# A change to a kernel

A Trainium2 kernel in Tile. Each change is traced through the code before it is run; then its result is given, and at the end why.

## The inputs

From the reference program:

~~~python
D_MODEL = 1024
BATCH = 1
SEQ = 1024
DEPTH = 1
N_MIXERS = 4
QBLOCK = 128
NORM_EPS = 1e-6
NEG_BIG = -1e30
F32 = jnp.float32
DA_HEADS = 8
DA_HEAD_DIM = 64
DA_IN_WIDTH = 3 * DA_HEADS * 2 * DA_HEAD_DIM
NSA_HEADS = 16
NSA_KV_GROUPS = 2
NSA_HEAD_DIM = 64
NSA_QBLOCK = 64
CMP_BLOCK = 32
CMP_STRIDE = 16
CMP_HIDDEN = 256
SEL_BLOCK = 64
N_SELECT = 8
WINDOW = 512
NSA_IN_WIDTH = NSA_HEADS * NSA_HEAD_DIM + 6 * NSA_KV_GROUPS * NSA_HEAD_DIM + 3 * NSA_HEADS
GDN_HEADS = 8
GDN_HEAD_DIM = 128
GDN_CHUNK = 64
GDN_IN_WIDTH = 4 * GDN_HEADS * GDN_HEAD_DIM + 2 * GDN_HEADS
CONV_WIDTH = 4
LRU_WIDTH = D_MODEL
LRU_BLOCKS = 4
LRU_C = 8.0
N_GROUPS = 4
EXPERTS_PER_GROUP = 4
N_EXPERTS = N_GROUPS * EXPERTS_PER_GROUP
TOP_K_IN_GROUP = 2
D_EXPERT = 512
kernel_name = 'hybrid_interleaved_diffattn_nsa_gdn_rglru_hmoe'
~~~

The reference program's inputs, by name, type and shape:

~~~text
x: float32 [1, 1024, 1024]
norm_mix: float32 [1, 1024]
norm_ffn: float32 [1, 1024]
da_w_in: float32 [1, 1024, 3072]
da_q_norm: float32 [1, 64]
da_k_norm: float32 [1, 64]
da_lambda_q1: float32 [1, 64]
da_lambda_k1: float32 [1, 64]
da_lambda_q2: float32 [1, 64]
da_lambda_k2: float32 [1, 64]
da_subln: float32 [1, 128]
da_w_out: float32 [1, 1024, 1024]
nsa_w_in: float32 [0, 1024, 1840]
nsa_q_norm: float32 [0, 64]
nsa_k_norm: float32 [0, 3, 64]
nsa_cmp_pos: float32 [0, 2, 32, 64]
nsa_cmp_w1: float32 [0, 2, 2048, 256]
nsa_cmp_w2: float32 [0, 2, 256, 64]
nsa_w_out: float32 [0, 1024, 1024]
gdn_w_in: float32 [0, 1024, 4112]
gdn_conv_w: float32 [0, 4, 3072]
gdn_a_log: float32 [0, 8]
gdn_dt_bias: float32 [0, 8]
gdn_out_norm: float32 [0, 128]
gdn_w_out: float32 [0, 1024, 1024]
lru_w_in: float32 [0, 1024, 2048]
lru_conv_w: float32 [0, 4, 1024]
lru_conv_b: float32 [0, 1024]
lru_w_a: float32 [0, 4, 256, 256]
lru_b_a: float32 [0, 1024]
lru_w_x: float32 [0, 4, 256, 256]
lru_b_x: float32 [0, 1024]
lru_lambda: float32 [0, 1024]
lru_w_out: float32 [0, 1024, 1024]
moe_w_group: float32 [1, 1024, 4]
moe_b_group: float32 [1, 4]
moe_w_router: float32 [1, 1024, 16]
moe_b_router: float32 [1, 16]
moe_w_gate: float32 [1, 16, 1024, 512]
moe_w_up: float32 [1, 16, 1024, 512]
moe_w_down: float32 [1, 16, 512, 1024]
~~~

## The kernel

This version passes the check below. Parts that the changes do not touch are left out, as marked.

~~~python
from contextlib import ExitStack
import concourse.bass as bass
import concourse.tile as tile
from concourse import mybir
from concourse._compat import with_exitstack
F32 = mybir.dt.float32
F32R = mybir.dt.float32r
BF = mybir.dt.bfloat16
I32 = mybir.dt.int32
AF = mybir.ActivationFunctionType
OP = mybir.AluOpType
AX = mybir.AxisListType
PSUM = bass.MemoryType.PSUM
DRAM = bass.MemoryType.DRAM
T = 1024
D = 1024
H = 8
NT = T // 128
NK = D // 128
LAMBDA_INIT = 0.2
EPS = 1e-6
NE = 16
FE = 512
CAP = 140
REM = CAP - 128
XW = D + NE
RSQRT_MAGIC = 0x5F3759DF
@with_exitstack
def trunk_layer_kernel(ctx, tc, a, out):
    nc = tc.nc
    vec, act, pool, pe, sp = nc.vector, nc.scalar, nc.gpsimd, nc.tensor, nc.sync
    ctx.enter_context(tc.manual_schedule())
    cst = ctx.enter_context(tc.tile_pool(name="cst", bufs=1))
    dram = ctx.enter_context(tc.tile_pool(name="dram", bufs=1, space=DRAM))
# ... lines 35 to 37 left out
    def rsqrt(src, n, pl, tag, eng=None, bufs=2):
# ... lines 39 to 41 left out
        eng.tensor_scalar(y.bitcast(I32), src.bitcast(I32), -0.5, float(RSQRT_MAGIC), op0=OP.mult, op1=OP.add)
        for _ in range(3):
            eng.tensor_mul(u, y, y)
            if eng is pool:
                eng.tensor_mul(u, u, src)
                eng.tensor_scalar(u, u, -0.5, 1.5, op0=OP.mult, op1=OP.add)
                eng.tensor_mul(y, y, u)
            else:
                eng.scalar_tensor_tensor(u, u, -0.5, src, op0=OP.mult, op1=OP.mult)
                eng.scalar_tensor_tensor(y, u, 1.5, y, op0=OP.add, op1=OP.mult)
        return y
    def rsqrt_half(h):
        t = rt.tile([128, 2], F32, name="rs_h")
        y, u = t[:, 0:1], t[:, 1:2]
        vec.tensor_scalar(y.bitcast(I32), h.bitcast(I32), -0.5, float(RSQRT_MAGIC - (1 << 22) - (1 << 30)),
                          op0=OP.mult, op1=OP.add)
        for _ in range(3):
            vec.scalar_tensor_tensor(u, y, h, y, op0=OP.mult, op1=OP.mult)
            vec.scalar_tensor_tensor(y, u, 1.5, y, op0=OP.add, op1=OP.mult)
        return y
    ident = cst.tile([128, 128], F32, name="ident")
    pool.memset(ident, 0.0)
    pool.affine_select(ident, ident, pattern=[[1, 128]], compare_op=OP.not_equal, fill=1.0,
# ... lines 65 to 70 stand in the diff
    wp = ctx.enter_context(tc.tile_pool(name="wp", bufs=11))
    def big_tile(shape, dt, name, apart=False):
        return big.tile(shape, dt, name=name, tag="b8x" if apart else "b8", bufs=2 if apart else 6)
    def w_tile(shape, dt, name):
        return wp.tile(shape, dt, name=name, tag="w")
    rt = ctx.enter_context(tc.tile_pool(name="rt", bufs=1))
    wr = rt.tile([128, NK, 20], F32, name="wr")
    b20 = rt.tile([128, 20], F32, name="b20")
    gcol = rt.tile([128, NK], F32, name="gcol")
    ramp = rt.tile([128, 4], F32, name="ramp")
    before = rt.tile([128, 128], BF, name="before")
    ones = rt.tile([128, 128], BF, name="ones")
    slot1 = rt.tile([128, CAP], BF, name="slot1")
    iota16 = rt.tile([128, NE], F32, name="iota16")
    tokp = rt.tile([128, NT, 4], BF, name="tokp")
    dump = rt.tile([128, 2], F32, name="dump")
    rmask = rt.tile([128, 4], F32, name="rmask")
    thr = rt.tile([128, 8], F32, name="thr")
    rank1 = rt.tile([128, NT, NE], F32, name="rank1")
# ... lines 90 to 96 stand in the diff
        with nc.allow_non_contiguous_dma(reason="small vectors"):
            sp.dma_start(gcol, a["norm_ffn"].rearrange("o (c p) -> p (o c)", p=128))
            sp.dma_start(wr[:, :, 0:4], a["moe_w_group"].rearrange("o (c p) g -> p (o c) g", p=128))
            sp.dma_start(wr[:, :, 4:20], a["moe_w_router"].rearrange("o (c p) g -> p (o c) g", p=128))
            for n, lo, k in (("moe_b_group", 0, 4), ("moe_b_router", 4, 16)):
                sp.dma_start(b20[:, lo:lo + k], bass.AP(tensor=a[n].tensor, offset=a[n].offset,
                                                          ap=[[0, 128], [1, k]]))
        pool.tensor_mul(wr, wr, gcol[:, :, None].to_broadcast([128, NK, 20]))
# ... lines 105 to 107 left out
        pool.iota(iota16, pattern=[[1, NE]], base=0, channel_multiplier=0, **imp)
        pool.iota(slot1, pattern=[[1, CAP]], base=1, channel_multiplier=0, **imp)
        pool.iota(dump[:, 0:1], pattern=[[0, 1]], base=T, channel_multiplier=1, **imp)
        pool.iota(dump[:, 1:2], pattern=[[0, 1]], base=-T, channel_multiplier=-1, **imp)
        pool.memset(ones, 1.0)
        pool.affine_select(before, ones, pattern=[[1, 128]], compare_op=OP.is_gt, fill=0.0,
                           base=0, channel_multiplier=-1)
        pool.memset(rmask, 1.0)
        pool.affine_select(rmask, rmask, pattern=[[-REM, 4]], compare_op=OP.is_ge, fill=0.0,
                           base=0, channel_multiplier=1)
        pool.affine_select(rmask, rmask, pattern=[[REM, 4]], compare_op=OP.is_ge, fill=0.0,
                           base=REM - 1, channel_multiplier=-1)
        pool.iota(tokp[:, :, 0], pattern=[[1, NT]], base=0, channel_multiplier=0, **imp)
        pool.iota(tokp[:, :, 1], pattern=[[0, NT]], base=0, channel_multiplier=1, **imp)
        pool.memset(tokp[:, :, 2:4], 1.0)
# ... lines 123 to 128 stand in the diff
            vec.tensor_scalar(pm[:, e * 128:e * 128 + 128], slot1[:, :128], rank1[:, t, e:e + 1], None,
                              op0=OP.is_equal)
        def rem():
            vec.tensor_tensor(pm[:, NE * 128:].rearrange("p (b j s) -> p b j s", b=4, j=4),
                              slot1[:, None, None, 128:].to_broadcast([128, 4, 4, REM]),
# ... lines 134 to 149 stand in the diff
            return
        for r in parts:
            es = slice(r[0], r[-1] + 1)
# ... lines 153 to 162 stand in the diff
            u = rt.tile([128, 2, NE], F32, name="ixs", bufs=2)
            tok, d = u[:p, 0, :n], u[:p, 1, :n]
            vec.scalar_tensor_tensor(tok, src[:p, :, 0], 128.0, src[:p, :, 1], op0=OP.mult, op1=OP.add)
            vec.tensor_scalar(d, src[:p, :, 2], dump[:p, 1:2], dump[:p, 0:1], op0=OP.mult, op1=OP.add)
            vec.tensor_add(sidx[:p, lo:lo + n], tok, d)
    hT = {}
    es_ps, es_att = ExitStack(), ExitStack()
    psS = es_ps.enter_context(tc.tile_pool(name="psS", bufs=2, space=PSUM))
    psQ = es_ps.enter_context(tc.tile_pool(name="psQ", bufs=1, space=PSUM))
    att = es_att.enter_context(tc.tile_pool(name="att", bufs=1))
    bias = att.tile([128, T], F32, name="bias")
    pool.iota(bias, pattern=[[1, T]], base=-(T - 128), channel_multiplier=-1,
              allow_small_or_imprecise_dtypes=True)
    pool.affine_select(bias, bias, pattern=[[-1, T]], compare_op=OP.is_ge, fill=-1e30,
                       base=T - 128, channel_multiplier=1)
    W = {}
    WC = ((0, 3), (3, 6), (6, 8))
    def load_w(h):
        for j, (c0, c1) in enumerate(WC):
            if j < 2:
                r = w_tile([128, 3, 384], F32, "wraw")
            else:
                r = att.tile([128, 2, 384], F32, name="wraw2")
            for c in range(c0, c1):
                sp.dma_start(r[:, c - c0].rearrange("p (s e) -> p s e", s=3), w_in[:, c, :, h, :])
            W["r", h, j] = r
    def split_w(h, c):
        j = c // 3
        if c % 3 == 0:
            W["H", h, j] = w_tile([128, 3, 384], F32R, "wH")
            W["L", h, j] = w_tile([128, 3, 384], F32R, "wL")
# ... lines 194 to 196 left out
        vec.scalar_tensor_tensor(wl, r, g, f(wh), op0=OP.mult, op1=OP.subtract)
    xt, RX = {}, {}
    def load_x(t):
        xt[t] = w_tile([128, D], F32, "xraw")
        sp.dma_start(xt[t], xin[t])
    def norm_x(tiles, eng):
        n = len(tiles)
        ss = att.tile([128, 2], F32, name="ssx", bufs=2)[:, :n]
        for i, t in enumerate(tiles):
            sq = att.tile([128, D], F32, name="sqx", tag="pdT", bufs=2)
            act.activation(sq, xt[t], AF.Square, accum_out=ss[:, i:i + 1])
        eng.tensor_scalar(ss, ss, 1.0 / D, EPS, op0=OP.mult, op1=OP.add)
        r = rsqrt(ss, n, att, f"x{n}", eng, 8)
        for i, t in enumerate(tiles):
            RX[t] = r[:, i:i + 1]
    def transpose_x(t):
        x = xt[t]
        hT[t] = big_tile([128, 2, NK, 128], F32R, "hT", t < 2)
        both = []
        if t % 2 and t < 4:
            p8 = psS.tile([128, NK, 128], F32, name="tp8", tag="sc")
        for g in range(2):
            ps = p8[:, 4 * g:4 * g + 4] if t % 2 and t < 4 else psQ.tile([128, 4, 128], F32, name="tp", bufs=2)
# ... lines 220 to 222 left out
            both.append((ps, hT[t][:, 0, 4 * g:4 * g + 4], hT[t][:, 1, 4 * g:4 * g + 4]))
        for ps, hh, hl in both:
            act.activation(hh, ps, AF.Copy)
        for ps, hh, hl in both:
            vec.tensor_sub(hl, ps, f(hh))
    gm8 = att.tile([NK, 128], F32, name="gm8")
    sp.dma_start(gm8, a["norm_mix"].rearrange("o (c p) -> (o c) p", p=128))
# ... lines 230 to 235 left out
    for al in ALS:
        for c in range(2):
            other = slice(64 * (1 - c), 64 * (2 - c))
            vec.tensor_scalar(al[other, c], ident[other, None, :].to_broadcast([64, 2, 128]), 0.0, None, op0=OP.mult)
    QK, SS = {}, {}
    LEAD = 4
    def qkv(h, t, part):
        if part == 0:
            if h == 0 and t < LEAD and t % 2:
                qkv.ps = psQ.tile([128, 384], F32, name="qkv", tag="po", bufs=1)
            elif (8 * h + t >= LEAD and (t - LEAD) % NT in (0, 2)):
                qkv.ps = psS.tile([128, 384], F32, name="qkv", tag="sc")
            else:
                qkv.ps = psQ.tile([128, 384], F32, name="qkv", tag="qkv", bufs=1)
        ps = qkv.ps
        for c in range(4 * part, 4 * part + 4):
# ... lines 252 to 254 left out
        if part == 1:
            rs = RX[t]
# ... lines 257 to 263 left out
            act.activation(v[:, 0], ps[:, 256:], AF.Copy, scale=rs)
            act.activation(qk.rearrange("p a b -> p (a b)"), ps[:, :256], AF.Copy, scale=rs)
            vec.scalar_tensor_tensor(v[:, 1], ps[:, 256:], rs, f(v[:, 0]), op0=OP.mult, op1=OP.subtract)
            sq = att.tile([128, 4, 64], F32, name="sqk")
            act.activation(sq.rearrange("p a b -> p (a b)"), qk.rearrange("p a b -> p (a b)"), AF.Square)
            vec.tensor_reduce(SS[h, t // 2][:, t % 2], sq, axis=AX.X, op=OP.add)
            act.activation(vb, f(v[:, 0]), AF.Copy)
    QN = {}
    def qk_norm(h, p):
        ss = SS.pop((h, p)).rearrange("p a b -> p (a b)")
        pool.tensor_scalar(ss, ss, 1.0 / 64, EPS, op0=OP.mult, op1=OP.add)
        rs = rsqrt(ss, 8, att, "qk")
        qk = QK.pop((h, p))
        qn = att.tile([128, 2, 4, 64], F32, name="qn")
        QN[h, p] = qn
        pool.tensor_mul(qn.rearrange("p j a b -> p (j a) b"), qk.rearrange("p j a b -> p (j a) b"),
                        rs[:, :, None].to_broadcast([128, 8, 64]))
    def qk_transpose(h, p):
        qn = QN.pop((h, p))
        if p == 0:
            KM[h] = att.tile([128, 2, T], F32R, name="KM")
# ... lines 285 to 287 left out
        k, q = (psQ.tile([128, 2, 128], F32, name="tp", bufs=2) for _ in range(2))
# ... lines 289 to 294 left out
        half = slice(0, 64), slice(64, 128)
        def kmt(part, c):
            return km[part, c, 2 * p * 128:(2 * p + 2) * 128].rearrange("p (j n) -> p j n", j=2)
        for c, (a, b) in enumerate((half, half[::-1])):
            act.activation(kmt(a, c), k[a], AF.Copy)
        for c, (a, b) in enumerate((half, half[::-1])):
            act.activation(ahp[a, c], q[a], AF.Copy, scale=gq[a, 0:1])
        for c, (a, b) in enumerate((half, half[::-1])):
            vec.tensor_sub(kmt(b, c), k[a], f(kmt(a, c)))
        for c, (a, b) in enumerate((half, half[::-1])):
            vec.scalar_tensor_tensor(alp[a, c], q[a], gq[a, 0:1], f(ahp[a, c]), op0=OP.mult, op1=OP.subtract)
            act.activation(ahp[b, c], f(ahp[a, c]), AF.Copy)
    S, SC, PDT, OU, SM = {}, {}, {}, {}, {}
    def scores(h, t):
# ... lines 309 to 311 left out
        st = [att.tile([128, T], F32, name=f"st{c}", bufs=2 - c) for c in range(2)]
        S[h, t] = st[0]
        if h not in SM:
            SM[h] = att.tile([128, NT, 4], F32, name="sm", bufs=2)
# ... lines 316 to 318 left out
        for c in range(2):
# ... lines 320 to 323 left out
            for k in range(n):
                ks = slice(k * wc, (k + 1) * wc)
# ... lines 326 to 328 left out
    def biased(h, t, c):
        st, sm, nm, tiles, n, wc, w = SC[h, t]
        sv = st[c][:, :w].rearrange("p (n w) -> p n w", n=n)
        bv = bias[:, T - w:].rearrange("p (n w) -> p n w", n=n)
        vec.tensor_tensor_reduce(sv, tiles[c][:, :n, :wc], bv, -1.0, 3e38, OP.add, OP.min, nm[:, c:c + 1])
# ... lines 334 to 355 left out
    def pv(h, t):
# ... lines 357 to 362 left out
        ps = psQ.tile([128, 2, 128], F32, name="po", bufs=1)
# ... lines 364 to 375 left out
        vec.tensor_reduce(o, ps.rearrange("p a b -> p b a"), axis=AX.X, op=OP.add)
# ... lines 377 to 379 left out
    def o_norm(h):
        ou, sso = OU[h]
        sm = SM.pop(h)
        e = att.tile([128, 2, NT], F32, name="epso")
        pool.tensor_mul(e[:, 0], sm[:, :, 0], sm[:, :, 0])
        pool.tensor_scalar(e[:, 0], e[:, 0], EPS, None, op0=OP.mult)
        pool.tensor_scalar(e[:, 1], sso, 1.0 / 128, None, op0=OP.mult)
        pool.tensor_add(e[:, 0], e[:, 0], e[:, 1])
        r = rsqrt(e[:, 0], NT, att, "o")
        for g in range(2):
            pool.tensor_mul(ou[g], ou[g], r[:, 4 * g:4 * g + 4, None].to_broadcast([128, 4, 128]))
    def o_transpose(h):
        ou, sso = OU.pop(h)
        oT = att.tile([128, T], F32, name="oT")
        for g in range(2):
            ps = psQ.tile([128, 4, 128], F32, name="tp", bufs=2)
# ... lines 396 to 400 left out
        if h < H - 2:
            sp.dma_start(o_dram[h], oT)
    wo, ot, xr, ORAW = {}, {}, {}, {}
    w_out = a["da_w_out"].rearrange("o (c p) d -> p (o c) d", p=128)
    o_view = o_dram.rearrange("h e t -> e h t")
    def load_gain():
        R["gain"] = w_tile([128, D], F32, "gffn")
        g = a["norm_ffn"]
        sp.dma_start(R["gain"], bass.AP(tensor=g.tensor, offset=g.offset, ap=[[0, 128], [1, D]]))
    def load_wout(k):
        wo["r", k] = w_tile([128, 2, 512], F32, "woraw")
        c, d = 2 * (k % 4), 512 * (k // 4)
        sp.dma_start(wo["r", k], w_out[:, c:c + 2, d:d + 512])
    def split_wout(k):
        wo[k] = big_tile([128, 2, 2, 512], F32R, "wo", k < 2)
        r = wo.pop(("r", k))
        act.activation(wo[k][:, 0], r, AF.Copy)
        (pool if k == NK - 1 else vec).tensor_sub(wo[k][:, 1], r, f(wo[k][:, 0]))
    def load_o(t):
        ORAW[t] = att.tile([128, H - 2, 128], F32, name="oraw")
        sp.dma_start(ORAW[t], o_view[:, :H - 2, t * 128:(t + 1) * 128])
    def load_res(t):
        xr[t] = w_tile([128, D], F32, "xres")
        sp.dma_start(xr[t], xin[t])
    def prep_o(t):
        oh = w_tile([128, H, 128], F32R, "oH")
        r = ORAW.pop(t)
        ol = w_tile([128, H, 128], F32R, "oL")
        for dst, src in ((slice(0, H - 2), r), (slice(H - 2, H - 1), ON[H - 2][:, None, t * 128:(t + 1) * 128])):
            act.activation(oh[:, dst], src, AF.Copy)
            vec.tensor_sub(ol[:, dst], src, f(oh[:, dst]))
        ot[t] = oh, ol
    def o_norm1(t):
# ... lines 434 to 437 left out
        pool.tensor_scalar(e[:, 0:1], e[:, 0:1], EPS, None, op0=OP.mult)
        pool.tensor_scalar(e[:, 1:2], sso[:, t:t + 1], 1.0 / 128, None, op0=OP.mult)
        pool.tensor_add(e[:, 0:1], e[:, 0:1], e[:, 1:2])
        r = rsqrt(e[:, 0:1], 1, att, "o1")
        o = ou[t // 4][:, t % 4]
        pool.tensor_scalar(o, o, r, None, op0=OP.mult)
    def o_transpose1(t):
        ou, sso = OU[H - 1]
        oh, ol = ot[t]
        ps = psQ.tile([128, 4, 128], F32, name="tp", bufs=2)
        pe.transpose(ps[:, 0], ou[t // 4][:, t % 4], ident)
        act.activation(oh[:, H - 1], ps[:, 0], AF.Copy, scale=sub08)
        vec.scalar_tensor_tensor(ol[:, H - 1], ps[:, 0], sub08, f(oh[:, H - 1]),
                                 op0=OP.mult, op1=OP.subtract)
    def out_proj(t, half, c0=0, c1=NK):
        if c0 == 0:
            if t < 4 or half == 0:
                out_proj.ps = psQ.tile([128, 512], F32, name="op", tag="qkv", bufs=1)
            else:
                out_proj.ps = psS.tile([128, 512], F32, name="op", tag="sc")
        ps = out_proj.ps
        oh, ol = ot[t]
        hs = slice(512 * half, 512 * half + 512)
        for c in range(c0, c1):
            for o, w in ((oh, 0), (oh, 1), (ol, 0)):
                pe.matmul(ps, lhsT=o[:, c], rhs=wo[4 * half + c // 2][:, w, c % 2],
                          start=(c == 0 and o is oh and w == 0), stop=(c == NK - 1 and o is ol))
        if c1 == NK:
            vec.tensor_add(xr[t][:, hs], ps, xr[t][:, hs])
    R = {}
    def square(t, half=None):
        if t not in R:
            R[t] = w_tile([128, XW], F32, "xn"), rt.tile([128, 2], F32, name="ss2", bufs=2)
        xn, ss = R[t]
        cs, k = (slice(0, D), 0) if half is None else (slice(512 * half, 512 * half + 512), half)
        junk = xn[:, cs] if half is None else R["T", t][0][:, 4:].rearrange("p a b -> p (a b)")
        act.activation(junk, xr[t][:, cs], AF.Square, accum_out=ss[:, k:k + 1])
    def residual(t):
        ot.pop(t)
        x2 = xr[t]
        sp.dma_start(out[t * 128:(t + 1) * 128], x2)
        if t == 0:
            sp.dma_start(out[T:], x2)
        square(t)
        xn, ss = R[t]
        pool.tensor_scalar(ss[:, 0:1], ss[:, 0:1], 1.0 / D, EPS, op0=OP.mult, op1=OP.add)
        R[t] = xn, rsqrt(ss[:, 0:1], 1, rt, "x2")
    def times_gain(t, x, q, scale=None):
        dst = R[t][0][:, :D].rearrange("p (c q) -> p q c", q=128)[:, q]
        src, gain = (y.rearrange("p (q c) -> p q c", c=NK)[:, q] for y in (x, R["gain"]))
        if scale is None:
            vec.tensor_mul(dst, src, gain)
        else:
            vec.scalar_tensor_tensor(dst, src, scale, gain, op0=OP.mult, op1=OP.mult)
    def route_x(t, halves=(0, 1)):
        if 0 in halves:
            if t < 5:
                xT = att.tile([128, NK, 128], F32, name="x2T", tag="pdT", bufs=2)
            else:
                xT = w_tile([128, NK, 128], F32, "x2T")
            R["T", t] = xT, psS.tile([128, NK, 128], F32, name="tp8", tag="sc")
        xT, ps = R["T", t]
        for k in range(4 * halves[0], 4 * halves[-1] + 4):
            pe.transpose(ps[:, k], xr[t][:, k * 128:(k + 1) * 128], ident)
        for g in halves:
            act.activation(xT[:, 4 * g:4 * g + 4], ps[:, 4 * g:4 * g + 4], AF.Copy)
    def logits(t, c0=0, c1=NK):
        if c0 == 0:
            R["l", t] = psQ.tile([128, 32], F32, name="lg", tag="tp", bufs=2)
        for c in range(c0, c1):
            pe.matmul(R["l", t][:, :20], lhsT=R["T", t][0][:, c], rhs=wr[:, c], start=(c == 0), stop=(c == NK - 1))
    fill = []
    class Interleaved:
        def __getattr__(self, name):
            def call(*args, **kw):
                r = getattr(nc.vector, name)(*args, **kw)
                if fill:
                    fill.pop(0)()
                return r
            return call
    def flush():
        while fill:
            fill.pop(0)()
    def route(t):
        if t >= 0:
            logits(t)
            route_b(t)
        flush()
    iv = Interleaved()
    def others_of(eq, name):
        w = rt.tile([128, 5], F32, name=name, bufs=2)
        iv.tensor_tensor_reduce(w[:, :4], eq, ramp, 1.0, 0.0, OP.mult, OP.max, w[:, 4:5])
        iv.tensor_scalar(w[:, :4], w[:, :4], w[:, 4:5], -1e30, op0=OP.not_equal, op1=OP.mult)
        return w[:, :4]
    def route_b(t):
        xn, rs = R[t]
        x2, ps = xr.pop(t), R.pop(("l", t))
        R.pop(("T", t))
        lg = rt.tile([128, 20], F32, name="lg", bufs=2)
        iv.scalar_tensor_tensor(lg, ps[:, :20], rs, b20, op0=OP.mult, op1=OP.add)
# ... lines 538 to 543 stand in the diff
        lm = rt.tile([128, 4, 4], F32, name="lm", bufs=2)
        m8 = rt.tile([128, 8], F32, name="m8", bufs=2)
        i8 = rt.tile([128, 8], mybir.dt.uint32, name="i8", bufs=2)
        i2 = rt.tile([128, 2], F32, name="i2", bufs=2)
        k = rt.tile([128, 2, NE], F32, name="k16", bufs=2)
        o1, c2 = k[:, 0], k[:, 1]
        sel = rt.tile([128, NE], BF, name="sel", bufs=2)
        iv.tensor_reduce(s[:, 0:1], lg[:, :4], axis=AX.X, op=OP.max, negate=True)
        act.activation(e4, lg[:, :4], AF.Exp, bias=s[:, 0:1], accum_out=s[:, 1:2])
        iv.tensor_scalar(eq, lg[:, :4], s[:, 0:1], 0.0, op0=OP.add, op1=OP.is_equal)
        out_g = others_of(eq, "og")
        iv.tensor_tensor(lm, lg[:, 4:].rearrange("p (g e) -> p g e", g=4),
                         out_g[:, :, None].to_broadcast([128, 4, 4]), op=OP.add)
        lm = lm.rearrange("p g e -> p (g e)")
        iv.max(m8, lm)
        iv.max_index(i8, m8, lm)
        act.activation(s[:, 4:5], m8[:, 0:1], AF.Exp, scale=-1.0, bias=m8[:, 1:2])
# ... lines 561 to 576 stand in the diff
        ps = psQ.tile([128, 32], F32, name="rk", tag="tp", bufs=2)
        pe.matmul(ps[:, :16], lhsT=before, rhs=sv, start=True, stop=True)
        pe.matmul(ps[:, 16:], lhsT=ones, rhs=sv, start=True, stop=True)
        r = rt.tile([128, NE], F32, name="rk1", bufs=2)
        vec.tensor_add(r, ps[:, :16], cnt1)
        vec.tensor_mul(rank1[:, t], r, sv)
        vec.tensor_add(cnt1, ps[:, 16:], cnt1)
        R["pm", t], todo = index_masks(t)
        fill.extend(todo)
    def route_i(t, part=None, tag="po"):
        index_add(t, R["pm", t], psQ, tag, t == 0, part, 2 if tag == "tp" else 1)
    def load_params():
        load_params.lqk = lqk = w_tile([128, 4, 64], F32, "lqk")
        with nc.allow_non_contiguous_dma(reason="small vectors"):
            for i, n in enumerate(("da_lambda_q1", "da_lambda_k1", "da_lambda_q2", "da_lambda_k2")):
                sp.dma_start(lqk[:, i], bass.AP(tensor=a[n].tensor, offset=a[n].offset, ap=[[0, 128], [1, 64]]))
            for i, n in enumerate(("da_q_norm", "da_k_norm")):
                for s in range(2):
                    sp.dma_start(gq[64 * s:64 * s + 64, i:i + 1], a[n].rearrange("o d -> d o"))
            sp.dma_start(sub08, a["da_subln"].rearrange("o d -> d o"))
    def lambda_and_gains():
        ld = att.tile([128, 2], F32, name="ld")
        lqk = load_params.lqk
        lj = w_tile([128, 64], F32, "lj")
        for i in range(2):
            vec.tensor_tensor_reduce(lj, lqk[:, 2 * i], lqk[:, 2 * i + 1], 1.0, 0.0, OP.mult, OP.add, ld[:, i:i + 1])
        act.activation(ld, ld, AF.Exp)
        vec.scalar_tensor_tensor(nlam, ld[:, 1:2], -LAMBDA_INIT, ld[:, 0:1], op0=OP.add, op1=OP.subtract)
        vec.scalar_tensor_tensor(gq[:, 0:1], gq[:, 0:1], 0.125, gq[:, 1:2], op0=OP.mult, op1=OP.mult)
        vec.tensor_scalar(sub08, sub08, 1.0 - LAMBDA_INIT, None, op0=OP.mult)
# ... lines 607 to 612 left out
    ps = psQ.tile([128, 4, 128], F32, name="tp", bufs=2)
    for _ in range(8):
# ... lines 615 to 621 left out
    def on(f_, g, *args):
        if 0 <= g < NT * H:
            f_(g // NT, g % NT, *args)
    def on1(f_, t, *args):
        if 0 <= t < NT:
            f_(t, *args)
    E0, LATE = NT * H - LEAD, 5
    def more_tokens(q):
        if q + 2 < NT:
# ... lines 631 to 633 left out
            if q + 5 < NT:
                load_x(q + 5)
    def crossings(g, h, t):
        if g % 2 and 0 <= g + 1 < NT * H:
            qk_transpose((g + 1) // NT, (g + 1) % NT // 2)
        if t == 4 and 0 < h < H - 1:
            o_transpose(h - 1)
    for g in range(-LEAD, E0 + LATE):
        h, t = divmod(g, NT)
        q = g + LEAD
        e = g - E0
        if t == 0 and 0 <= h < H:
            vec.tensor_scalar(bias, bias, 0.5, None, op0=OP.mult)
# ... lines 647 to 669 left out
        if 0 < e + NT < NT - 1:
            c = e + NT - 1
# ... lines 672 to 676 left out
        if e >= 0:
            on1(route_x, e - 1)
            on1(route_i, e - 3)
            on1(route_r, e - 2)
# ... lines 681 to 696 left out
        if q % 2 and q < NT * H:
            qk_norm(q // NT, q % NT // 2)
        if t == (1 if h < H - 1 else 0) and 0 < h < H:
            o_norm(h - 1)
        if q > 0:
            more_tokens(q)
        if g == -LEAD:
            load_params()
        if g == -LEAD + 1:
            lambda_and_gains()
            load_w(1)
        if e == -2:
# ... lines 709 to 714 stand in the diff
            load_gain()
            for c in range(4):
                load_wout(c)
        if e == -1:
            for c in (NK - 2, NK - 1):
                split_wout(c)
            o_transpose1(0)
            load_o(1)
            load_res(0)
        on1(o_norm1, g - 1 - NT * (H - 1))
    def late(e):
        out_proj(e, 0, 0, 4)
        route_x(e - 1)
        route_i(e - 3, None, "tp")
        route_r(e - 2)
        flush()
# ... lines 731 to 734 left out
        if e + 1 < NT:
# ... lines 736 to 740 left out
    def last(start):
        t = NT - 1
        def warm_up(n):
            warm = psQ.tile([128, 512], F32, name="warm", tag="qkv", bufs=1)
            for _ in range(n):
                pe.matmul(warm, lhsT=before, rhs=ones[:, None, :].to_broadcast([128, 4, 128]), start=True, stop=True)
        out_proj(t, 0, 0, 4)
        route_x(t - 1)
        route_i(t - 3)
        route_r(t - 2)
        flush()
# ... lines 752 to 758 left out
        xn, ss = R[t]
        pool.tensor_scalar(ss[:, 0:1], ss[:, 0:1], -0.5 / D, -0.5 * EPS, op0=OP.mult, op1=OP.add)
        x2 = xr[t]
        times_gain(t, x2, slice(0, 64))
        route_i(t - 2)
        out_proj(t, 1, 4, NK)
        square(t, 1)
        logits(t, 0, 4)
        warm_up(1)
        route_x(t, (1,))
# ... lines 769 to 811 stand in the diff
    es_att.close()
    wg = a["moe_w_gate"].rearrange("o e (p c) f -> p (o e) c f", p=128)
    wu = a["moe_w_up"].rearrange("o e (p c) f -> p (o e) c f", p=128)
    wd = a["moe_w_down"].rearrange("o e (c p) d -> p (o e) c d", p=128)
    def moe_round(index):
        with ExitStack() as es:
            mo = es.enter_context(tc.tile_pool(name="mo", bufs=1))
# ... lines 819 to 824 left out
            raw, full, WH, WL, X, Y, HX, XR, YR = {}, {}, {}, {}, {}, {}, {}, {}, {}
            def load(g, queue=sp):
# ... lines 827 to 829 left out
                e = order[n]
                src = wd[:, e, :, 512 * (k - 4):512 * (k - 4) + 512] if k >= 4 else \
                    (wg, wu)[k // 2][:, e, 4 * (k % 2):4 * (k % 2) + 4]
                if g == NR - 1:
                    raw[g] = [w_tile([128, 2, 512], F32, "raw") for _ in range(2)]
                    for i, r in enumerate(raw[g]):
                        sp.dma_start(r, src[:, 2 * i:2 * i + 2])
# ... lines 837 to 841 left out
                queue.dma_start(r, src)
                raw[g] = r[:, :2], r[:, 2:]
                full[g] = r
            def split_h(g):
                if g < len(tiles):
# ... lines 847 to 850 left out
                    for i, r in enumerate(raw[g]):
                        act.activation(WH[g][:, 2 * i:2 * i + 2], r, AF.Copy)
            def split_l(g):
                if g < len(tiles):
                    WL[g] = mo.tile([128, 4, 512], BF, name="mL", bufs=4)
                    if g in full:
                        vec.tensor_sub(WL[g], full[g], f(WH[g]))
# ... lines 858 to 874 stand in the diff
                    p = ps.tile([128, NK, 4 * REM], F32, name="tp0", tag="gu", bufs=3)
                else:
                    p = ps.tile([128, NK, 4 * REM], F32, name="tp", bufs=2)
                for c in range(NK):
                    pe.transpose(p[:, c], x[:4 * REM, c * 128:(c + 1) * 128], ident[:4 * REM, :4 * REM])
                xr = mo.tile([128, NK, 4 * REM], F32, name="xr")
                act.activation(xr, p, AF.Copy)
                cr = mo.tile([128, 5], F32, name="cr", bufs=2)
                vec.tensor_tensor_reduce(cr[:4 * REM, :4], x[:4 * REM, D + b::4], rmask[:4 * REM], 1.0, 0.0,
                                         OP.mult, OP.add, cr[:4 * REM, 4:5])
                XR[b] = xr, cr
            def xpose(n):
                x = X["g", n]
# ... lines 888 to 895 left out
                def main():
                    for g in range(2):
                        gs = slice(4 * g, 4 * g + 4)
                        act.activation(xT[:, gs, 0, :128], tp[g], AF.Copy)
                        vec.tensor_sub(xT[:, gs, 1, :128], tp[g], f(xT[:, gs, 0, :128]))
                def rem():
                    b, j = divmod(n, 4)
                    r = XR[b][0][:, :, REM * j:REM * j + REM]
# ... lines 904 to 906 left out
                    X["T", n] = xT, xb
                return main, rem
            def products(g, res, rhs, rb, c0, nc_):
                wh, wl = WH.pop(g), WL.pop(g)
# ... lines 911 to 921 left out
                for do, pair in zip(order_, (0, 0, 2, 2)):
                    for i in (pair, pair + 1):
                        for c in range(c0, c0 + 4):
                            do(i, c)
            def results():
                return [ps.tile([128, 2, 512], F32, name="gu", bufs=3) for _ in range(2)]
            def add_halves(dst, res, then=None):
                for d, p in zip(dst, res):
                    act.activation(d, p[:, :, CAP:2 * CAP], AF.Copy)
                for i, (d, p) in enumerate(zip(dst, res)):
# ... lines 932 to 956 left out
            def gate(n, behind=None):
                def silu():
                    GT[n] = [mo.tile([128, 2, CAP], F32, name="gt", bufs=2) for _ in res]
                    add_halves(GT[n], res)
                    for gt in GT[n]:
                        act.activation(gt, gt, AF.Silu)
                xT, xb = X["T", n]
                res = results()
                half(res, xT, xb, 0, NK, behind)
                half(res, xT, xb, 4, NK, silu)
            def up(n, first, second):
                def hidden():
                    if b:
                        b()
                    HX[n] = hx, hb = w_tile([128, 4, 2, CAP], F32R, "hx"), mo.tile([128, 4, CAP], BF, name="hb", bufs=2)
                    ut = [mo.tile([128, 2, CAP], F32, name="ut", bufs=2) for _ in res]
                    add_halves(ut, res, lambda i: vec.tensor_mul(ut[i], GT[n][i], ut[i]))
                    for i in range(2):
                        qs = slice(2 * i, 2 * i + 2)
# ... lines 976 to 978 left out
                xT, xb = X["T", n]
                res = results()
                a_ = first() if first else ()
                half(res, xT, xb, 0, NK, lambda: [do() for do in a_])
                b = second() if second else None
                half(res, xT, xb, 4, NK, hidden)
            def down(n, q, first=None):
# ... lines 986 to 989 left out
                if q == 0:
                    Y[n] = w_tile([128, NK, CAP], F32, "yT")
                res = results()
                a_ = first() if first else None
                half(res, *HX[n], 0, 4, out_)
            def finish(n):
                b, j = divmod(n, 4)
                y = Y.pop(n)
                if j == 0:
                    YR[b] = mo.tile([128, NK, 4, REM], F32, name="yr", bufs=2)
                act.activation(YR[b][:, :, j], y[:, :, 128:], AF.Copy)
                return add(lambda c: y[:, c, :128], 128, order[n], X["g", n][:, D + order[n]:D + order[n] + 1])
            def finish_rem(b):
                yr = YR.pop(b)
                return add(lambda c: yr[:, c].rearrange("p a b -> p (a b)"), 4 * REM, NE + b, XR[b][1][:4 * REM, 4:5])
            def add(part, m, col, cw):
                tp = []
                for g in range(2):
                    tp.append(ps.tile([128, 4, 128], F32, name="tp", bufs=2))
                    for k in range(4):
                        pe.transpose(tp[g][:m, k], part(4 * g + k), ident)
                def rest():
                    yo = w_tile([128, D], F32, "yo")
                    for g in range(2):
                        act.activation(yo[:m, 512 * g:512 * g + 512], tp[g][:m].rearrange("p a b -> p (a b)"), AF.Copy,
                                       scale=cw)
                    pool.indirect_dma_start(out=out[:, :], out_offset=bass.IndirectOffsetOnAxis(ap=sidx[:m, col:col + 1], axis=0),
                                            in_=yo[:m], in_offset=None, compute_op=OP.add)
                return rest
            def start(part):
                if part == 0:
                    split_h(0)
                    for g in range(5, NR):
                        load(g)
                elif part == 1:
                    pass
                elif part == 2:
                    split_l(0)
                elif part == 3:
                    split_h(1)
                elif part == 4:
                    load(0 + NR)
                elif part == 5:
# ... lines 1033 to 1041 stand in the diff
            ps = es.enter_context(tc.tile_pool(name="psm", bufs=1, space=PSUM))
            main, rem = xpose(0)
            main()
            xpose_rem(0)
            warm = ps.tile([128, 128], F32, name="warm", tag="gu", bufs=3)
# ... lines 1047 to 1052 stand in the diff
            def after(n):
                if n in (5, 9, 13):
# ... lines 1055 to 1061 stand in the diff
                    if n % 4 == 1 and n + 3 < NE:
                        gather_rem((n + 3) // 4)
                up(n, lambda: xpose(n + 1), None)
                gate(n + 1)
                if n == NE - 2:
                    up(NE - 1, None, None)
                down(n, 0, (lambda: finish(n - 1)) if n else None)
                after(n)
# ... lines 1070 to 1075 left out
    def general_rounds():
        mx = rt.tile([128, 10], F32, name="mx")
        vec.tensor_reduce(mx[:, 0:1], cnt1, axis=AX.X, op=OP.max)
        vec.tensor_scalar(mx[:, 1:9], thr, 1.0, mx[:, 0:1], op0=OP.add, op1=OP.is_lt)
        vec.tensor_reduce(mx[:, 9:10], mx[:, 1:9], axis=AX.X, op=OP.add)
        vec.tensor_copy(nround, mx[:, 9:10])
        n = nc.values_load(nround[0:1, 0:1], min_val=0, max_val=8)
        with tc.For_i(0, n):
            vec.tensor_scalar(rank1, rank1, -float(CAP), None, op0=OP.add)
            moe_round(next_index)
    def next_index(start):
        with tc.tile_pool(name="psi", bufs=1, space=PSUM) as psi:
            for t in range(NT):
                pm, todo = index_masks(t)
# ... lines 1090 to 1099 stand in the diff
            late(e)
        return last(start)
    moe_round(first_index)
    general_rounds()
_INS = ["x", "norm_mix", "norm_ffn", "da_w_in", "da_q_norm", "da_k_norm", "da_lambda_q1", "da_lambda_k1",
        "da_lambda_q2", "da_lambda_k2", "da_subln", "da_w_out", "moe_w_group", "moe_b_group", "moe_w_router",
        "moe_b_router", "moe_w_gate", "moe_w_up", "moe_w_down"]
def kernel(**inputs):
# ... lines 1108 to 1116 left out
    out = nc.dram_tensor("out_0_dram", (T + 128, D), F32, kind="ExternalOutput").ap()
# ... lines 1118 to 1120 left out
    return r.results[0]["out_0_dram"][:T].reshape(1, T, D)
~~~

## The check

Each version is built for the chip and then run in the instruction-level simulator with its race detector on. The run must end, and the outputs must be finite and agree with the reference within bounds. A version can fail by a data race, a semaphore race, a deadlock, NaN or inf, wrong values, a read of memory that it has not written, or a refusal by the build. The simulator fills memory that was never written with NaN and refuses most reads of bytes that still belong to an earlier tile. Tile gives a tile its slot at its first write; tiles of one tag take their slots in the order in which the code first writes them, while other ready work may be reordered; a deadlock over slots is found when the kernel is built. The race detector takes semaphore waits and drains, with what follows from them, as order. Queue order serves between TensorE's matmuls and transposes, except in the row-tile case below; on another engine it does not order a compute instruction's write after an earlier compute instruction's read, whatever the distance. It also counts as data races, when nothing orders them, two engines on one PSUM bank and 32-partition quadrant, reads included; two matmuls from different row tiles of one tiling mode into one bank and quadrant; and two Pool instructions in which different Q7 cores both read or both write the same 16 partitions, the cores being counted from each operand's start partition. A wait on an engine's compute instruction covers its earlier compute instructions. Most reads of SBUF or PSUM bytes last written under another tensor's name are refused, padding included.

## Change 1, to the kernel above

~~~diff
--- before.py
+++ after.py
@@ -65,6 +65,7 @@
                        base=0, channel_multiplier=-1)
     o_dram = dram.tile([H - 2, 128, T], F32, name="o_dram")
     xn_dram = dram.tile([T, XW], F32, name="xn_dram")
+    wt_dram = dram.tile([T, NE], F32, name="wt_dram")
     xin = a["x"].rearrange("b (t p) d -> (b t) p d", p=128)
     w_in = a["da_w_in"].rearrange("o (c p) (s h e) -> p (o c) s h e", p=128, s=3, h=H)
     big = ctx.enter_context(tc.tile_pool(name="big", bufs=1))
@@ -90,7 +91,8 @@
     cnt1 = rt.tile([128, NE], F32, name="cnt1")
     ia = rt.tile([128, NE, 4], F32, name="ia")
     ir = rt.tile([128, 4, 4], F32, name="ir")
-    gidx = rt.tile([128, NE + 4], I32, name="gidx")
+    gidx = rt.tile([128, NE + 7], I32, name="gidx")
+    gx = gidx[:, NE + 4:]
     sidx = rt.tile([128, NE + 4], I32, name="sidx")
     nround = rt.tile([128, 1], I32, name="nround")
     def routing_constants():
@@ -123,6 +125,7 @@
         pool.memset(cnt1, 1.0)
     order = [4 * j + b for b in range(4) for j in range(4)]
     FIRST, REST = order[:2], (range(1, 4), range(5, NE))
+    AT = {e: i for i, e in enumerate(FIRST + [NE])}
     def index_masks(t):
         pm = w_tile([128, NE * CAP], BF, "pm")
         def main(e):
@@ -134,16 +137,21 @@
                               rank1[:, t].rearrange("p (j b) -> p b j", b=4)[:, :, :, None].to_broadcast([128, 4, 4, REM]),
                               op=OP.is_equal)
         return pm, [lambda e=e: main(e) for e in FIRST] + [rem] + [lambda e=e: main(e) for r in REST for e in r]
-    def index_add(t, pm, ps_pool, tag, first, part=None, bufs=1):
+    def index_add(t, pm, ps_pool, tag, first, part=None, bufs=1, ahead=None):
         ps = ps_pool.tile([128, NE + 4, 4], F32, name="ix", tag=tag, bufs=bufs)
         parts = {None: [range(NE)], 0: [range(e, e + 1) for e in FIRST], 1: REST}[part]
+        both = [(t, pm)] if ahead is None else [ahead, (t, pm)]
         for r in parts:
             for e in r:
-                pe.matmul(ps[:, e], lhsT=pm[:, e * 128:e * 128 + 128], rhs=tokp[:, t], start=True, stop=True)
+                for u, m in both:
+                    pe.matmul(ps[:, e], lhsT=m[:, e * 128:e * 128 + 128], rhs=tokp[:, u], start=(u == both[0][0]),
+                              stop=(u == t))
         if part != 1:
             for b in range(4):
-                m = NE * 128 + b * 4 * REM
-                pe.matmul(ps[:4 * REM, NE + b], lhsT=pm[:, m:m + 4 * REM], rhs=tokp[:, t], start=True, stop=True)
+                c = NE * 128 + b * 4 * REM
+                for u, m in both:
+                    pe.matmul(ps[:4 * REM, NE + b], lhsT=m[:, c:c + 4 * REM], rhs=tokp[:, u], start=(u == both[0][0]),
+                              stop=(u == t))
         if first:
             vec.tensor_copy(ia, ps[:, :NE])
             vec.tensor_copy(ir[:4 * REM], ps[:4 * REM, NE:])
@@ -153,10 +161,13 @@
             vec.tensor_add(ia[:, es], ps[:, es], ia[:, es])
         if part != 1:
             vec.tensor_add(ir[:4 * REM], ps[:4 * REM, NE:], ir[:4 * REM])
-    def gather_index(lo, hi):
+    def gather_index(lo, hi, apart=True):
         src, p = (ia[:, lo:hi], 128) if hi <= NE else (ir, 4 * REM)
         u = rt.tile([128, NE], F32, name="ixu", bufs=2)[:p, :hi - lo]
         vec.scalar_tensor_tensor(u, src[:p, :, 0], 128.0, src[:p, :, 1], op0=OP.mult, op1=OP.add)
+        if apart and lo in AT:
+            vec.tensor_scalar(gx[:p, AT[lo]:AT[lo] + 1], u[:, :1], float(XW), None, op0=OP.mult)
+            return lambda: gather_index(lo, hi, False)
         vec.tensor_copy(gidx[:p, lo:hi], u)
     def scatter_index():
         for p, lo, n, src in ((128, 0, NE, ia), (4 * REM, NE, 4, ir)):
@@ -538,6 +549,7 @@
         if t == NT - 1:
             act.activation(xn[:, :D], xn[:, :D], AF.Copy, scale=rs)
             sp.dma_start(xn_dram[t * 128:(t + 1) * 128, :D], xn[:, :D])
+            R["xn"] = xn
         s = rt.tile([128, 8], F32, name="rs", bufs=2)
         e4 = rt.tile([128, 4], F32, name="e4", bufs=2)
         eq = rt.tile([128, 4], F32, name="eq", bufs=2)
@@ -561,16 +573,19 @@
         iv.tensor_copy(i2, i8[:, :2])
         iv.tensor_scalar(o1, iota16, i2[:, 0:1], None, op0=OP.is_equal)
         iv.scalar_tensor_tensor(sel, iota16, i2[:, 1:2], o1, op0=OP.is_equal, op1=OP.add)
-        iv.scalar_tensor_tensor(s[:, 5:6], s[:, 4:5], 1.0, s[:, 1:2], op0=OP.add, op1=OP.mult)
-        iv.reciprocal(s[:, 5:6], s[:, 5:6])
-        iv.tensor_mul(s[:, 6:7], s[:, 5:6], s[:, 4:5])
-        iv.tensor_scalar(c2, iota16, i2[:, 1:2], s[:, 6:7], op0=OP.is_equal, op1=OP.mult)
-        iv.scalar_tensor_tensor(xn[:, D:], o1, s[:, 5:6], c2, op0=OP.mult, op1=OP.add)
-        if t < NT - 1:
-            times_gain(t, x2, slice(0, 128), rs)
-            sp.dma_start(xn_dram[t * 128:(t + 1) * 128], xn)
-        else:
-            sp.dma_start(xn_dram[t * 128:(t + 1) * 128, D:], xn[:, D:])
+        def weights():
+            iv.scalar_tensor_tensor(s[:, 5:6], s[:, 4:5], 1.0, s[:, 1:2], op0=OP.add, op1=OP.mult)
+            iv.reciprocal(s[:, 5:6], s[:, 5:6])
+            iv.tensor_mul(s[:, 6:7], s[:, 5:6], s[:, 4:5])
+            iv.tensor_scalar(c2, iota16, i2[:, 1:2], s[:, 6:7], op0=OP.is_equal, op1=OP.mult)
+            iv.scalar_tensor_tensor(xn[:, D:], o1, s[:, 5:6], c2, op0=OP.mult, op1=OP.add)
+            sp.dma_start(wt_dram[t * 128:(t + 1) * 128], xn[:, D:])
+        if t == NT - 1:
+            R[t] = sel
+            return weights
+        weights()
+        times_gain(t, x2, slice(0, 128), rs)
+        sp.dma_start(xn_dram[t * 128:(t + 1) * 128], xn)
         R[t] = sel
     def route_r(t):
         sv = R.pop(t)
@@ -709,6 +724,7 @@
             load_o(0)
         if g == 9:
             routing_constants()
+            sp.dma_start(xn_dram[(NT - 1) * 128:, D:], iota16)
         if t == 3 and 0 <= h < H - 2:
             load_w(h + 2)
         if g == E0 - NT - 1:
@@ -769,43 +785,46 @@
         warm_up(3)
         logits(t, 4)
         ot.pop(t)
-        x_sum = xr[t]
+        sp.dma_start(out[t * 128:(t + 1) * 128], xr[t])
         times_gain(t, x2, slice(64, 128))
         vec.scalar_tensor_tensor(ss[:, 1:2], ss[:, 1:2], -0.5 / D, ss[:, 0:1], op0=OP.mult, op1=OP.add)
         R[t] = xn, rsqrt_half(ss[:, 1:2])
+        route_r(t - 1)
+        first, rest = fill[:3], fill[3:]
+        fill.clear()
+        weights = route_b(t)
         start(3)
-        route_r(t - 1)
-        rest = fill[3:]
-        del fill[3:]
-        route_b(t)
-        sp.dma_start(out[t * 128:(t + 1) * 128], x_sum)
         start(5)
-        flush()
         warm_up(6)
-        route_i(t - 1, 0)
+        for do in first:
+            do()
         route_r(t)
         for _ in range(3):
             fill.pop(0)()
-        route_i(t, 0)
-        for e in FIRST:
-            gather_index(e, e + 1)
-        gather_index(NE, NE + 4)
+        index_add(t, R["pm", t], psQ, "po", False, 0, 1, (t - 1, R["pm", t - 1]))
+        later = [gather_index(e, e + 1) for e in FIRST] + [gather_index(NE, NE + 4)]
         start(6)
+        for do in later:
+            do()
+        weights()
+        sp.dma_start(xn_dram[t * 128:(t + 1) * 128, D:], R["xn"][:, D:])
         warm_up(10)
         for do in rest:
             do()
         route_i(t - 1, 1)
-        flush()
+        start(7)
         start(2)
         start(4)
-        warm_up(8)
+        for _ in range(8):
+            fill.pop(0)()
+        warm_up(5)
         def other_experts(ps_pool):
             index_add(t, R["pm", t], ps_pool, "gu", False, 1, 3)
             for r in REST:
                 gather_index(r[0], r[-1] + 1)
             scatter_index()
         es_ps.close()
-        return other_experts
+        return flush, other_experts
     late(LATE)
     prep_o(LATE + 2)
     o_transpose1(LATE + 2)
@@ -858,17 +877,20 @@
                         return
                     for i, r in enumerate(raw[g]):
                         vec.tensor_sub(WL[g][:, 2 * i:2 * i + 2], r, f(WH[g])[:, 2 * i:2 * i + 2])
-            def gather(n):
-                e = order[n]
-                x = w_tile([128, XW], F32, "xg")
-                pool.indirect_dma_start(out=x, out_offset=None, in_=xn_dram[:, :],
-                                        in_offset=bass.IndirectOffsetOnAxis(ap=gidx[:, e:e + 1], axis=0))
-                X["g", n] = x
-            def gather_rem(b):
-                x = w_tile([128, XW], F32, "xgr")
-                pool.indirect_dma_start(out=x[:4 * REM], out_offset=None, in_=xn_dram[:, :],
-                                        in_offset=bass.IndirectOffsetOnAxis(ap=gidx[:4 * REM, NE + b:NE + b + 1], axis=0))
-                X["gr", b] = x
+            def rows(x, m, col, what=None):
+                dst, src = {None: (x[:m], xn_dram[:, :]), 0: (x[:m, :D], xn_dram.rearrange("t (d o) -> (t d) o", o=1)),
+                            1: (x[:m, D:], wt_dram[:, :])}[what]
+                ix = gidx[:m, col:col + 1] if what != 0 else gx[:m, AT[col]:AT[col] + 1]
+                pool.indirect_dma_start(out=dst, out_offset=None, in_=src,
+                                        in_offset=bass.IndirectOffsetOnAxis(ap=ix, axis=0))
+            def gather(n, what=None):
+                if what != 1:
+                    X["g", n] = w_tile([128, XW], F32, "xg")
+                rows(X["g", n], 128, order[n], what)
+            def gather_rem(b, what=None):
+                if what != 1:
+                    X["gr", b] = w_tile([128, XW], F32, "xgr")
+                rows(X["gr", b], 4 * REM, NE + b, what)
             def xpose_rem(b):
                 x = X["gr", b]
                 if b == 0:
@@ -1033,9 +1055,10 @@
                     for g in range(2, 5):
                         split_h(g)
                 else:
-                    gather(0)
-                    gather_rem(0)
-                    gather(1)
+                    what = part - 6
+                    gather(0, what)
+                    gather_rem(0, what)
+                    gather(1, what)
             for g in range(5):
                 load(g)
             rest = index(start)
@@ -1047,6 +1070,8 @@
             for _ in range(12):
                 pe.matmul(warm, lhsT=before, rhs=ones, start=True, stop=True)
             rem()
+            if rest:
+                rest[0]()
             for g in (1, 2, 3):
                 split_l(g)
                 load(g + NR)
@@ -1055,7 +1080,7 @@
                     finish_rem((n - 1) // 4 - 1)()
                 if n % 4 == 2 and n + 2 < NE:
                     xpose_rem(n // 4 + 1)
-            gate(0, lambda: rest(ps) if rest else None)
+            gate(0, lambda: rest[1](ps) if rest else None)
             for n in range(NE - 1):
                 if n + 2 < NE:
                     gather(n + 2)
@@ -1090,10 +1115,12 @@
                 for do in todo:
                     do()
                 index_add(t, pm, psi, "ix", t == 0)
-        gather_index(0, NE)
-        gather_index(NE, NE + 4)
+        for lo, hi in [(e, e + 1) for e in FIRST] + [(r[0], r[-1] + 1) for r in REST] + [(NE, NE + 4)]:
+            do = gather_index(lo, hi)
+            if do:
+                do()
         scatter_index()
-        for part in range(7):
+        for part in range(8):
             start(part)
     def first_index(start):
         for e in range(LATE + 1, NT - 1):
~~~

### Trace

1. The diff in its order.
 - New DRAM tile `wt_dram` [1024, 16]. `gidx` grows from 20 to 23 int32 columns, with `gx` as its last three. `AT` is added.
 - `index_add` gains `ahead`, which puts two matmuls on each PSUM column group. `gather_index` gains `apart`, which writes `gx` and returns a closure.
 - `route_b` puts the weight work in `weights()`, stores to `wt_dram`, keeps `R["xn"]`, and defers for t = 7.
 - `iota16` is stored into the last 128 rows of `xn_dram[:, D:]` at g = 9.
 - `last` reorders mask work, index matmuls, gathers and weights, and returns a pair.
 - `gather`/`gather_rem` go through `rows`. `start` gets parts 6 and 7. `moe_round` calls `rest[0]()` and later `rest[1](ps)`. `next_index` runs 8 parts.

2. `AT`: `order` begins 0, 4, so `FIRST` = [0, 4] and `AT` = {0:0, 4:1, 16:2}. Columns 20, 21, 22 of `gidx` are `gx[0..2]`, which fit 23. In bytes per partition, 80 becomes 92, so space is no issue. `REST` calls begin at lo = 1 and 5, neither in `AT`, so `other_experts` writes `gidx` directly.

3. Does `ahead` keep the accumulation right? For t = 7, `both` = [(6, pm6), (7, pm7)]. On column e, u = 6 has start True, stop False; u = 7 has start False, stop True. The Trainium skill's PSUM page says a start matmul clears the written bits of the whole bank in the quadrants it touches, so a group open elsewhere in the bank would be lost. Here the second matmul of e follows its first at once, and the next start comes after that group is complete. Cleared bits of finished columns do not alter their data. The remainder groups have M = 4·12 = 48, two quadrants, and the same pairing. Both matmuls of a pair write the same columns and partitions. The sum is exact.

4. Is each token tile counted once? Tile 5 goes in by `route_i(t - 2)` and tile 4 by `route_i(t - 3)`. Part 0 of tile 6 was `route_i(t - 1, 0)`, now removed and carried by `ahead`. Part 1 of tile 6 remains. Part 0 of tile 7 is here, and part 1 is in `other_experts`. `ia` for 0 and 4 and `ir` are complete before `gather_index`.

5. Fill counts. `route_r(6)` extends `fill` by 2 + 1 + 3 + 11 = 17 after a `flush()`. Three go to `first`, 14 to `rest`, and `fill` is cleared. `route_b(7)` then finds it empty, which `Interleaved` permits. `first` runs before the combined matmuls, so masks 0, 4 and rem of pm6 exist. `route_r(7)` adds 17 and three are popped, leaving 14. `weights()` makes five `iv` calls, leaving 9. Eight pops leave 1, so `pop(0)` never meets an empty list. `flush`, returned first, writes the last mask (e = 15) in `rest[0]()`, before `rest[1](ps)` in `gate(0, ...)` reads it. `rest` for tile 6 runs before `route_i(t - 1, 1)`. Mask order is closed.

6. Do the deferred operands survive? `weights()` for t = 7 uses `s`, `k16`, `i2`, each `bufs=2` in `rt`. Between `route_b(7)` and `weights()` the allocations in `rt` are `rk1` and `ixu`; neither has those tags. `ixu` has six uses over two slots, each consumed by the next VectorE instruction, and the closures allocate afresh rather than hold an old `u`.

7. PSUM tag "tp": logits 7 first, then `rk` of tile 6, then `rk` of tile 7. The last is written only after `route_b(7)` reads the logits at its first `iv` instruction. `route_r(6)` still precedes `route_b(7)`, and there is no cycle.

8. Could longer life of `xn` deadlock the 11 "w" slots? `xn` now lives until the D: store after `start(6)`, and three gather tiles are written in between. Held there on the printed lines: pm6, pm7, xn7, two `raw` tiles of g = NR - 1, and the three gather tiles, eight in all. The gain, residual and transposed tiles have no later reader. Other "w" users in the left-out lines cannot be counted, but 8 of 11 leaves room. If slots went round in turn, the gather tiles would take those first written 11 to 9 before them, while xn7 is followed only by pm6 and pm7.

9. Indices. `gx` = tok·1040, at most 1023·1040 = 1,063,920, below 2^24, exact in fp32 and in the int32 write. Empty slots sum to 0, a valid row. The view `"t (d o) -> (t d) o"` has one element per row, so index tok·1040 is the start of row tok. The destination `x[:m, :D]` asks for 1024 contiguous elements, ending at most at 1,064,944 of 1,064,960. In the remainder case p = 48, `u[:, :1]` is b = 0 and goes to `gx[:48, 2:3]`, the one `gather_rem(0, 0)` reads. That the builder takes a destination row wider than the indexed row is not shown; the printed form depends on it.

10. Who writes what the gathers read? Rows 0 to 895 of `xn_dram` come whole from `route_b`. For t = 7 the `:D` part is stored in `route_b(7)` before `start(6)`. The D: part has `iota16` from g = 9, after `routing_constants()` writes `iota16`, so the view over all of `xn_dram` touches no unwritten byte. Those numbers are not copied, as D columns end before column 1024. `wt_dram` is written for all eight tiles, the last in `weights()`, before `start(7)`. `gidx` columns 0, 4 and 16 to 19 are written by the `later` closures, also before `start(7)`.

11. Is the final D: store unordered against the early gather? The gather's source is the whole of `xn_dram`, so the later `sp.dma_start(xn_dram[...D:])` is a tracked write after a read, with a semaphore from Tile. That matters, since the Trainium skill's DMA page says DMAs are not ordered by engine or queue. `gather(2)` and later read `xn_dram[:, :]` after that store, again as a tracked read after write. The SP store waits for Pool gathers, which wait for `gx` and an earlier SP store; no cycle.

12. Tiles `xg` and `xgr` are written in two pieces: columns 0..1023, then 1024..1039 from `wt_dram`. Transposes read columns below D; `finish` and `xpose_rem` read D + e after both gathers. The split covers all 1040 columns.

13. The output store of `xr[t]` moved ahead of `route_b`. It follows `out_proj(t, 1, 4, NK)`, and later uses only read the tile, so its contents are final.

14. Later rounds: the new list calls `gather_index(0,1)`, `(4,5)`, `(1,4)`, `(5,16)`, `(16,20)`, and runs `do` where one is returned. All 20 `gidx` columns and three `gx` columns are filled. Parts 6 and 7 give `what` 0 and 1. `next_index` returns None, guarded by `if rest`.

15. Weighing: nothing traced fails. The riskiest new access is the element-granular gather from `xn_dram` beside the late store into its D: columns; the whole-tensor source pattern orders that store, and the `iota16` store covers the unwritten bytes. The remaining risk is the builder's acceptance of that gather form and uncounted slots in left-out lines. The forecast is a pass.

Verdict before the run: it passes the check (chance of passing: 82 in 100).

### Result

The version passed the check. It also gave the right result on a Trainium2 chip.

## Why change 1 passed

A near version was refused by the build:

~~~text
ValueError: Not enough space for pool "mo" with 89 kb per partition, max_allocated=0 in MemoryType.SB. There was 88.96875 kb per partition left
  Pool allocated at kernel.py:836
  line 1145, in kernel: trunk_layer_kernel(tc, aps, out)
~~~

From that version to this one:

~~~diff
--- before.py
+++ after.py
@@ -92,6 +92,6 @@
     ia = rt.tile([128, NE, 4], F32, name="ia")
     ir = rt.tile([128, 4, 4], F32, name="ir")
-    gidx = rt.tile([128, NE + 4], I32, name="gidx")
-    gx = rt.tile([128, 3], mybir.dt.int32, name="gx")
+    gidx = rt.tile([128, NE + 7], I32, name="gidx")
+    gx = gidx[:, NE + 4:]
     sidx = rt.tile([128, NE + 4], I32, name="sidx")
     nround = rt.tile([128, 1], I32, name="nround")
@@ -162,11 +162,11 @@
         if part != 1:
             vec.tensor_add(ir[:4 * REM], ps[:4 * REM, NE:], ir[:4 * REM])
-    def gather_index(lo, hi):
+    def gather_index(lo, hi, apart=True):
         src, p = (ia[:, lo:hi], 128) if hi <= NE else (ir, 4 * REM)
-        u = rt.tile([128, NE], F32, name="ixu", bufs=4)[:p, :hi - lo]
+        u = rt.tile([128, NE], F32, name="ixu", bufs=2)[:p, :hi - lo]
         vec.scalar_tensor_tensor(u, src[:p, :, 0], 128.0, src[:p, :, 1], op0=OP.mult, op1=OP.add)
-        if lo in AT:
+        if apart and lo in AT:
             vec.tensor_scalar(gx[:p, AT[lo]:AT[lo] + 1], u[:, :1], float(XW), None, op0=OP.mult)
-            return lambda: vec.tensor_copy(gidx[:p, lo:hi], u)
+            return lambda: gather_index(lo, hi, False)
         vec.tensor_copy(gidx[:p, lo:hi], u)
     def scatter_index():
@@ -725,4 +725,5 @@
         if g == 9:
             routing_constants()
+            sp.dma_start(xn_dram[(NT - 1) * 128:, D:], iota16)
         if t == 3 and 0 <= h < H - 2:
             load_w(h + 2)
~~~

The easiest place to break was SBUF space. The near version's message gives the rule: pool "mo" needs 89 KB per partition and 88.96875 KB was left, 32 bytes short if 89 is exact.

Two of the differing lines take bytes in `rt`, which stays open while "mo" opens. Tile pads an SBUF tile to 32 bytes per partition.
- A separate `gx` of 3 int32 is 12 bytes, padded to 32.
- `name="ixu", bufs=4` holds two more slots of 64 bytes than `bufs=2`, so 128 bytes.

Together these are 160 bytes. Without them 89.125 KB is left, so "mo" fits with 128 bytes to spare.

The passing form adds nothing to `rt`: `gidx = rt.tile([128, NE + 7], I32, name="gidx")` is 92 bytes where the old one was 80, and both pad to 96. `gx = gidx[:, NE + 4:]` lives in that padding.

With two `ixu` slots and three calls before the deferred copies, closures that kept their `u` would have held both slots when the third call needed one, likely a deadlock over slots. `return lambda: gather_index(lo, hi, False)` computes `u` afresh, and `apart` keeps that second call from deferring again. A version with `bufs=2` and the old closure was not run.

The trace in hindsight. The forecast was right. 

Step 6 comes nearest to the near version's lines: six `ixu` uses over two slots, with fresh closures. Step 2 was thin. Its 80 and 92 bytes are correct, but "so space is no issue" came without padding or a sum. The padded growth is 0, and only 128 bytes are spare. The pool total was not printed.

Step 8 rested on left-out lines and a guess about slot turns. Step 9 left open whether the builder takes a 1024-wide destination over a one-element row. The build, the simulator pass and the chip run settle both doubts for this version.

To carry over. When a change adds small tiles or raises `bufs` in a pool that stays open under a nearly full one, count each slot at its 32-byte padded size. When slots are then cut back, check that no deferred closure still holds a tile of that tag.
